# A change to a kernel

A Trainium2 kernel in raw Bass. Each change is traced through the code before it is run; then its result is given, and at the end why.

## The inputs

From the reference program:

~~~python
D_MODEL = 1024
BATCH = 1
SEQ = 128
DEPTH = 2
DEC_BATCH = 1
DEC_SEQ = 512
PAST_LEN = 128
GRID_W = 64
ROPE_BASE = 10000.0
NORM_EPS = 1e-6
NEG_INF = -1e30
QBLOCK = 128
N_BRANCH = 4
BRANCH_W = 256
RET_H = 4
RET_DK = 64
RET_DV = 64
RET_CHUNK = 128
WIN_HQ = 4
WIN_HKV = 2
WIN_HD = 64
WINDOW = 128
WIN_BLOCK = 128
DIFF_H = 4
DIFF_D = 32
DIFF_DV = 2 * DIFF_D
MLA_H = 4
MLA_NOPE = 64
MLA_ROPE = 32
MLA_V = 64
MLA_QRANK = 256
MLA_KVRANK = 128
D_FF = 2816
CONV_W = 3
IN_SPLITS = (RET_H * RET_DK, RET_H * RET_DK, RET_H * RET_DV, RET_H * RET_DV, WIN_HQ * WIN_HD, WIN_HKV * WIN_HD, WIN_HKV * WIN_HD, DIFF_H * 2 * DIFF_D, DIFF_H * 2 * DIFF_D, DIFF_H * DIFF_DV, MLA_QRANK, MLA_KVRANK, MLA_ROPE)
IN_WIDTH = sum(IN_SPLITS)
kernel_name = 'hybrid_diffusion_step'
~~~

The reference program's inputs, by name, type and shape:

~~~text
x_prompt: float32 [1, 128, 1024]
x_sample: float32 [1, 512, 1024]
state_ret: float32 [1, 2, 2, 4, 64, 64]
cache_win_k: float32 [1, 2, 128, 2, 64]
cache_win_v: float32 [1, 2, 128, 2, 64]
cache_diff_k: float32 [1, 2, 128, 4, 64]
cache_diff_v: float32 [1, 2, 128, 4, 64]
cache_mla_ckv: float32 [1, 2, 128, 128]
cache_mla_krope: float32 [1, 2, 128, 32]
c: float32 [1, 1024]
c_ctx: float32 [1024]
w_mod: float32 [2, 1024, 6144]
b_mod: float32 [2, 6144]
g_mix: float32 [2, 1024]
w_in: float32 [2, 1024, 2720]
ret_decay: float32 [2, 2, 4]
win_sink: float32 [2, 4]
diff_lambda: float32 [2, 4, 32]
g_diff: float32 [2, 64]
g_mla_q: float32 [2, 256]
w_mla_uq: float32 [2, 256, 384]
g_mla_kv: float32 [2, 128]
w_mla_ukv: float32 [2, 128, 512]
w_branch: float32 [2, 4, 256, 1024]
w_gate: float32 [2, 1024, 4096]
b_gate: float32 [2, 4096]
w_out: float32 [2, 1024, 1024]
g_ffn: float32 [2, 1024]
w_up: float32 [2, 1024, 5632]
b_up: float32 [2, 5632]
w_conv: float32 [2, 3, 5632]
b_conv: float32 [2, 5632]
w_down: float32 [2, 2816, 1024]
g_final: float32 [1024]
~~~

## The kernel

This version passes the check below. Parts that the changes do not touch are left out, as marked.

~~~python
import math
from contextlib import ExitStack
import numpy as np
import concourse.bass as bass
from concourse import mybir
F32 = mybir.dt.float32
F32R = mybir.dt.float32r
ACT = mybir.ActivationFunctionType
ALU = mybir.AluOpType
AX = mybir.AxisListType
P = 128
D = 1024
KD = D // P
# ... lines 14 to 16 left out
TOK = CTX + LAT
T = TOK // P
NL = LAT // P
HALF = TOK // 2
# ... lines 21 to 27 left out
BW = 256
# ... lines 29 to 31 left out
BANK = 512
# ... lines 33 to 36 left out
G_COLS = [(0, 512), (512, 512), (1024, 512), (1536, 512), (2304, 336), (2048, 336)]
# ... lines 38 to 56 left out
    at, where = 0, {}
# ... lines 58 to 89 left out
MOD_ORDER = [i for p in range(4) for i in (p, p + 4)] + list(range(8, 24))
PAIR_AT = {(g, dh, kh): 4 * g + 2 * dh + kh for g in range(2) for dh in range(2) for kh in range(2)}
def weight_units(li):
    mod = iter(MOD_ORDER[8 if li else 0:])
# ... lines 94 to 104 left out
    for kind, i in MLP:
# ... lines 106 to 110 left out
TURN_BANK = {"in": ((2, 3), (1, 4), (3, 5), (6, 7), (4, 5)), "ffn": ((2, 3), (0, 1), (4, 5), (2, 3), (6, 7))}
# ... lines 112 to 121 left out
RAW = 3
WS = 2
EARLY_HOME = {("mod", 1): RAW, ("mod", 5): RAW + 1, ("mod", 3): RAW + 2, ("mod", 7): RAW + 3}
def unit_homes():
    homes, ring = [], 0
    for kind, i, _, li in UNITS:
# ... lines 128 to 133 left out
HOME = unit_homes()
SPLIT_KEYS = [(kind, i) for kind, i, split, _ in LAYER_UNITS[0] if split]
assert SPLIT_KEYS == [(kind, i) for kind, i, split, _ in LAYER_UNITS[1] if split]
N_SPLIT = len(SPLIT_KEYS)
# ... lines 138 to 156 left out
    kind, i, _, li = UNITS[u]
    return 2 if kind == "up" or kind == "in" and i[0] == 5 or first_block(kind, i, li) is not None else 1
def loaded_count(u):
    return 16 * sum(unit_loads(v) for v in range(u + 1) if HOME[v] == HOME[u])
# ... lines 161 to 171 left out
def fill_order(br):
    n, at = br - 1, (8, 14, 18)[br - 1]
    gate = lambda c: ("gate", 16 * n + c)
    branch = lambda c: ("branch", 16 * n + c)
    mod, row = (lambda k: ("mod", at + k)), (lambda k: ("mod_row", at + k))
# ... lines 177 to 220 left out
def build(nc, a, outs):
# ... lines 222 to 224 left out
    with ctx:
        slab = nc.alloc_sbuf_tensor("slab", [P, (nc.sbuf_usable_end - 1344) // 4], F32)
        top = [1536]
        def at(name, shape, dtype=F32, offset=None):
            size = int(np.prod(shape[1:])) * 4
            if offset is None:
                offset = top[0]
                top[0] += (size + 31) // 32 * 32
            assert offset + size <= nc.sbuf_usable_end - 64, (name, offset + size)
            return nc.alloc_sbuf_tensor_at(name, shape, dtype, offset=offset)
# ... lines 235 to 237 left out
        h_hi, h_lo = at("h_hi", [P, KD, TOK], F32R), at("h_lo", [P, KD, TOK], F32R)
# ... lines 239 to 244 left out
        vcol = at("vcol", [P, 317])
        mcol = at("mcol", [P, 64])
        cond = at("cond", [P, 16])
        cond_c = at("cond_c", [P, KD, 34])
        mod = at("mod", [P, 48, 2])
# ... lines 250 to 269 left out
        BASE = (top[0] + 511) // 512 * 512
        Z0, Z1, TMP, PR, PTR, OR, FM, OTR = (BASE + b for b in (0, 10240, 20480, 26624, 36864, 41984, 47104, 69632))
# ... lines 272 to 282 left out
        probs = at("probs", [P, 4, TOK], offset=PR)
        probs_x = at("probs_x", [P, 2, TOK], offset=FM + 15488)
        probs_t = at("probs_t", [P, 2, T, P], offset=PTR)
        probs_u = {br: at(f"probs_u{br}", [P, 2, T, P], offset=o) for br, o in ((1, FM + 11264), (2, Z0), (3, Z1))}
# ... lines 287 to 292 left out
        sq_kv = at("sq_kv", [P, T, P], offset=PTR)
# ... lines 294 to 300 stand in the diff
        state_c = at("state_c", [P, 4, 64], offset=PR + 8192)
        wq_t, wk_t = at("wq_t", [P, 2, TOK], offset=FM), at("wk_t", [P, 2, KEYS], offset=FM + 5120)
        dq_t, dk_t = at("dq_t", [P, 2, TOK], offset=FM), at("dk_t", [P, 2, KEYS], offset=FM + 5120)
        dq_x = at("dq_x", [P, 2, TOK], offset=Z0 + 5120)
        mq_n, mk_n = at("mq_n", [P, 2, TOK], offset=FM), at("mk_n", [P, 2, KEYS], offset=FM + 10240)
        qr_t, qr_x, kr_t = at("qr_t", [P, TOK], offset=FM + 5120), at("qr_x", [P, TOK], offset=FM + 7680), at("kr_t", [P, KEYS], offset=FM + 16384)
        cq_t, ckv_t = at("cq_t", [P, 2, TOK], offset=PR), at("ckv_t", [P, KEYS], offset=PR + 5120)
# ... lines 308 to 356 left out
        ps = ctx.enter_context(nc.psum_tensor("ps", [P, 8 * BANK], F32))
        def state_of(r, n):
            return state0[:, r] if n == (0, NL - 1)[r] else states[:, r, n]
        def bank(b, lo=0, hi=BANK):
            return ps[:, b * BANK + lo:b * BANK + hi]
# ... lines 362 to 371 left out
        def row_cols(t):
            return slice(t * P, t * P + P)
        def tok2(b):
            return ps[:, b * BANK:(b + 2) * BANK].rearrange("p (a n) -> p a n", a=2)[:, :, 0:HALF]
# ... lines 376 to 378 left out
        class Signal:
            def __init__(self, name, per_layer=1):
                self.sem, self.per = ctx.enter_context(nc.semaphore(name)), per_layer
        raw_loaded = [Signal(f"raw_loaded{i}") for i in range(RAW + len(EARLY_HOME))]
        hi_done, lo_done, lo_vec = Signal("w_high_ready", N_SPLIT), Signal("w_low_ready"), Signal("w_low_by_vector")
# ... lines 384 to 392 stand in the diff
        ahead_done = Signal("modulation_ahead", 4)
        mvec_t, mvec_done = Signal("mod_vectors_transposed"), Signal("mod_vectors_ready")
        mod_done, scl_done = Signal("mod_ready", 20), Signal("scale_ready", 5)
        squared, rms_done, rstd_done, xn_done = Signal("row_squares"), Signal("row_rms"), Signal("row_rstd"), Signal("row_normed")
        t1_act = Signal("modulated_by_scalar")
        turn_mm, t1_done, hh_done, h_done = Signal("normed_turned"), Signal("modulated"), Signal("h_high"), Signal("h_ready")
# ... lines 399 to 402 left out
        b_mm, b_read, acc_sum = Signal("branch_chunk_product", 48), Signal("branch_chunk_gated", 48), Signal("gated_sum", 32)
# ... lines 404 to 410 stand in the diff
        ro_mm, ro_done = Signal("ret_out_product", T), Signal("ret_out_ready", T)
# ... lines 412 to 444 left out
        def counts(li):
            def now(sig, k):
                assert k > 0
                return li * sig.per + k
            return now
# ... lines 450 to 455 left out
        def query(br, t, h, m):
# ... lines 457 to 459 left out
            if br == 2:
                p0 = 64 * (h % 2) + 32 * m
                return dq_t[p0:p0 + 32, h // 2, cols]
            return None
        def keys(br, h, m, k0, n):
            if br == 1:
                return wk_t[64 * (h % 2):64 * (h % 2) + 64, h // 2, k0:k0 + n]
            if br == 2:
                p0 = 64 * (h % 2) + 32 * m
# ... lines 469 to 515 left out
        def unit_source(kind, i, li):
            one = slice(li, li + 1)
            cut = lambda ap: ap.rearrange("l (k p) n -> p (l k) n", p=P)
            if first_block(kind, i, li) is not None:
                b = first_block(kind, i, li)
                src = a["w_mod"][one].rearrange("l (k p) (s n) -> p (l k) s n", p=P, s=6)
# ... lines 522 to 536 left out
            if kind == "up":
                src = a["w_up"][one].rearrange("l (k p) (s f) -> p (l k) s f", p=P, s=2)
# ... lines 539 to 562 left out
        def parts_released(s):
# ... lines 564 to 571 left out
            if kind == "out":
                return (out_mm, T * (i[0] + 1)) if i[1] else (out_half, i[0] + 1)
# ... lines 574 to 581 stand in the diff
            load(rows[48:56, 0, :], vec("g_mix"))
            load(rows[56:64, 0, :], vec("g_ffn"))
            load(rows[64:96, 0, :], vec("b_gate"))
            load(rows[0:44, 1, :], vec("b_up"))
            load(rows[44:88, 1, :], vec("b_conv"))
            load(rows[88:89, 1, :].rearrange("p (a d) -> p a d", a=2), a["g_diff"][one].unsqueeze(1).to_broadcast([1, 2, 64]))
            load(rows[0:44, 2, :], taps(0))
            load(rows[44:88, 2, :], taps(1))
            load(rows[0:44, 3, :], taps(2))
        @block.sync
        def _(sp):
            def load_small(li):
                one = slice(li, li + 1)
                loads = [0]
                def load(dst, src):
                    loads[0] += 1
                    sp.dma_start(dst, src).then_inc(small.sem, 16)
# ... lines 599 to 612 left out
            sp.dma_start(const[:, 0:P], a["const"][:, 0:P]).then_inc(const_in.sem, 16)
            sp.dma_start(crow[0:8, :], a["c_ctx"].rearrange("(k p) -> k p", p=P)).then_inc(const_in.sem, 16)
            sp.dma_start(crow[8:16, :], a["c"].rearrange("b (k p) -> (b k) p", p=P)).then_inc(const_in.sem, 16)
            def load_start():
                sp.dma_start(x[:, 0:1, :], a["x_prompt"].rearrange("b p d -> p b d")).then_inc(start_loaded[0].sem, 16)
# ... lines 618 to 624 stand in the diff
                for kind, i, _, wl in LAYER_UNITS[li]:
                    u = UNIT_AT[wl, kind, i]
                    if li == 0 and (kind, i) == ("gate", (0, 0)):
                        load_small(0)
                        sp.dma_start(const[:, P:n_const], a["const"][:, P:n_const]).then_inc(tables_in.sem, 16)
                    if li + 1 < DEPTH and (kind, i) == ("up", 8):
                        sp.wait_ge(up_mm.sem, now(up_mm, 2))
                        load_rows(sp, li + 1)
                        load_small(li + 1)
                    src, k, n = unit_source(kind, i, wl)
                    dst = raw[HOME[u]][:, 0:k * n].rearrange("p (k n) -> p k n", k=k)
# ... lines 636 to 641 stand in the diff
                        elif unit_loads(u) == 2:
                            (c0, width), d0 = LAST_COLS[part], part * LAST_COLS[0][1]
                            src = a["w_in"][wl:wl + 1, i[1] * 512:(i[1] + 1) * 512, c0:c0 + width].rearrange("l (k p) n -> p (l k) n", p=P)
# ... lines 645 to 650 stand in the diff
                sp.wait_ge(y_done.sem, t + 1)
                dst = y_prompt.rearrange("b p d -> p b d") if t == 0 else y_sample[:, (t - 1) * P:t * P, :].rearrange("b p d -> p b d")
                sp.dma_start(dst, y_tm[:, t:t + 1, :]).then_inc(y_out.sem, 16)
            for half in range(2):
                cols = slice(half * BANK, half * BANK + BANK)
                sp.wait_ge(y_done.sem, T + half)
                sp.dma_start(y_sample[:, (NL - 1) * P:NL * P, cols].rearrange("b p d -> p b d"), y_tm[:, T - 1:T, cols]).then_inc(y_out.sem, 16)
# ... lines 658 to 663 stand in the diff
                    u = split_at(li, s)
                    n = unit_cols(u) // 2 if s in (1, HALF_BY_VECTOR) else unit_cols(u)
                    pool.wait_ge(hi_done.sem, now(hi_done, s + 1))
                    for c0 in range(0, n, 512):
                        c1 = min(n, c0 + 512)
                        ins = nc.gpsimd.tensor_tensor(w_lo[part_slot(li, s)][:, c0:c1], raw[HOME[u]][:, c0:c1], w_hi[part_slot(li, s)][:, c0:c1].bitcast(F32), ALU.subtract)
                    ins.then_inc(lo_done.sem, 1)
        @block.tensor
        def _(pe):
            mm, tr = nc.tensor.matmul, nc.tensor.transpose
            pe.wait_ge(const_in.sem, 48)
            tr(bank(7, 0, 16), crow[:, :], ident[0:16, 0:16]).then_inc(cond_t.sem, 1)
            def turn_vectors(b):
                for s, (n, c0) in enumerate(((96, 0), (89, 96), (88, 185), (44, 273))):
                    last = tr(bank(b, c0, c0 + n), rows[0:n, s, :], ident[0:n, 0:n])
                last.then_inc(vec_t.sem, 1)
            pe.wait_ge(cond_done.sem, 2)
            pe.wait_ge(made.sem, 4)
            for li in range(DEPTH):
                now = counts(li)
                def raw_unit(kind, i=0, layer=li):
                    u = UNIT_AT[layer, kind, i]
                    pe.wait_ge(raw_loaded[HOME[u]].sem, loaded_count(u))
                    _, k, n = unit_shape[u]
                    return raw[HOME[u]][:, 0:k * n].rearrange("p (k n) -> p k n", k=k)
                def split_unit(kind, i, layer=li):
                    s = SPLIT_KEYS.index((kind, i))
                    for sig, count in low_ready(layer, s):
                        pe.wait_ge(sig.sem, count)
                    _, k, n = unit_shape[split_at(layer, s)]
                    return [w[part_slot(layer, s)][:, 0:k * n].rearrange("p (k n) -> p k n", k=k) for w in (w_hi, w_lo)]
# ... lines 695 to 708 left out
                def mod_rows(layer, i, c0):
                    w = raw_unit("mod", i, layer)
                    for k in range(KD):
                        turns = w[:, k, :].rearrange("p (b g j) -> p g b j", g=4, j=32)
                        for g in range(4):
                            last = mm(ps[32 * g:32 * g + 32, c0:c0 + 64].rearrange("p (b j) -> p b j", j=32),
# ... lines 715 to 718 left out
                def mod_pair(p):
                    pe.wait_ge(mod_done.sem, now(mod_done, p))
                    mod_rows(0, p, pair_col(p))
                    mod_rows(0, p + 4, pair_col(p) + 64)
                def mod_first(b):
                    if b:
# ... lines 725 to 731 stand in the diff
                    if n % 4 < 2:
# ... lines 733 to 739 left out
                def mod_transpose(i):
                    pe.wait_ge(row_done.sem, now(row_done, i - 7))
                    pe.wait_ge(mod_done.sem, now(mod_done, i - 4))
                    for m in range(2):
                        c0 = mod_t_col(i) + 2 * m
# ... lines 745 to 752 stand in the diff
                        if k == 0:
                            pe.wait_ge(xn_done.sem, t + 1)
                        last = tr(bank(5, t * P, t * P + P), xn0[:, t, k * P:(k + 1) * P], ident)
                    last.then_inc(turn_mm.sem, 1)
                def turn_rows(layer, which, t):
                    pe.wait_ge(xn_done.sem, ROW_BASE[layer, which] + t + 1)
# ... lines 759 to 761 left out
                    if which == "in" and t == 3:
                        pe.wait_ge(x_down.sem, counts(layer - 1)(x_down, n_down))
                    if which == "ffn" and t == 4:
                        pe.wait_ge(x_out.sem, counts(layer)(x_out, 2 * T))
# ... lines 766 to 768 left out
                def first_product(turns):
                    n = G_COLS[0][1]
                    w_hl = [None, None]
                    for half, tiles in FIRST_SWEEPS:
                        if w_hl[half] is None:
                            w_hl[half] = split_unit("in", (0, half))
                        for t in tiles:
                            if half == 0:
                                pe.wait_ge(h_done.sem, TURN_BASE[li, "in"] + t + 1)
                            for k4 in range(4):
                                k = 4 * half + k4
                                for q, (xi, wi) in enumerate(((0, 0), (0, 1), (1, 0))):
                                    last = mm(bank(t, 0, n), (h_hi, h_lo)[xi][:, k, row_cols(t)], w_hl[half][wi][:, k4, :],
# ... lines 782 to 784 left out
                            elif t == T - 1:
# ... lines 786 to 791 stand in the diff
                        if (g, half) == (0, 0):
                            pe.wait_ge(lo_vec.sem, 1)
                            w_hl = [w[part_slot(li, 0)][:].rearrange("p (k n) -> p k n", k=4) for w in (w_hi, w_lo)]
                        else:
                            w_hl = split_unit("in", (g, half))
                        sweep = 4 if half == 0 else 3 if g == 0 else 0
# ... lines 798 to 805 stand in the diff
                            if k == 0 and g in (1, 4) and b < 2:
# ... lines 807 to 811 left out
                            for q, (xi, wi) in enumerate(((0, 0), (0, 1), (1, 0))):
                                last = mm(bank(b, 0, n), (h_hi, h_lo)[xi][:, k, t * P:(t + 1) * P], w_hl[wi][:, k4, :],
# ... lines 814 to 844 left out
                def gate_chunk(q, ks=range(KD)):
                    n, m, half = chunk_at(q)
                    w_hl = split_unit("gate", (n, m // 2))
# ... lines 848 to 853 left out
                def branch_chunk(q):
# ... lines 855 to 858 left out
                    if n == 0:
                        high = w0_hi[:, :, m * P:(m + 1) * P]
                    elif n == 1:
                        high = w1_hi[0][:, :, m * P:(m + 1) * P] if m < 4 else w1_hi[m - 3][:]
                    else:
                        high = w2_hi[m // 2][:, :, m % 2 * P:(m % 2 + 1) * P]
                    w_hl = [high, w3_lo[:, :, m * P:(m + 1) * P]]
# ... lines 866 to 876 left out
                def attention(br, ahead=None):
                    head0 = 4 * T * (br - 1)
                    for i in range(STEPS):
# ... lines 880 to 890 left out
                        if i < 4 * T and br == 2:
# ... lines 892 to 897 left out
                            for col, k0, n, crossed in ranges:
                                for m2 in range(2):
                                    p0 = 64 * ((h + crossed) % 2) + 32 * m2
# ... lines 901 to 905 left out
                        if i < 4 * T and br == 3 and i % 2 == 0:
# ... lines 907 to 918 left out
                            for col, k0, n, crossed in ranges:
                                for odd in range(2):
                                    p0 = 32 * ((h + odd + 2 * crossed) % 4)
# ... lines 922 to 945 left out
                        if LAG <= i < 4 * T + LAG:
# ... lines 947 to 955 left out
                            for j in range(nb):
                                at_ = ps[:, TAIL:TAIL + P] if j == 4 else bank(pt_bank(br, a_), j * P, j * P + P)
                                last = tr(at_, prob(m)[:, j * P:(j + 1) * P], ident)
                            last.then_inc(pt_mm.sem, 1)
# ... lines 960 to 978 stand in the diff
                        pe.wait_ge(t1_done.sem, TURN_BASE[li, "in"] + 4)
                        turn_vectors(7)
                    first_product({(0, 2): lambda: turn_rows(li, "in", 3), (1, 0): lambda: turn_rows(li, "in", 4), (0, 4): turn_rest})
                    pe.wait_ge(vec_done.sem, now(vec_done, 1))
# ... lines 983 to 986 left out
                fill(("gate", 0))
# ... lines 988 to 994 stand in the diff
                        last = tr(bank(2 + t % 2, j * P, j * P + P), z[0][:, t, j * P:(j + 1) * P], ident)
                    last.then_inc(rt_mm.sem, 1)
                fill(("gate", 1))
                for t in range(T):
# ... lines 999 to 1001 left out
                        pe.wait_ge(vc_done.sem, now(vc_done, 1 + t))
# ... lines 1003 to 1016 stand in the diff
                            for j in range(2):
                                last = mm(bank(2 * (t % 2) + odd, j * P, j * P + P), rqk[64 * odd:64 * odd + 64, 2 + j, t * P:(t + 1) * P],
                                          rqk[64 * odd:64 * odd + 64, j, t * P:(t + 1) * P], start=True, stop=True)
# ... lines 1020 to 1051 left out
                for r in range(3):
# ... lines 1053 to 1055 left out
                    for t in range(T + (r == 2)):
                        if r == 2:
                            src = z[0][:, t, 256:384] if t < T else cache[:, 0:128]
                        else:
                            src = z[0][:, t, r * P:(r + 1) * P]
# ... lines 1061 to 1079 left out
                for r in range(4):
# ... lines 1081 to 1084 left out
                    for t in range(T + (r >= 2)):
                        src = z[0][:, t, r * P:(r + 1) * P] if t < T else cache[:, 256 + (r - 2) * P:256 + (r - 1) * P]
# ... lines 1087 to 1212 left out
                def out_sweep(dh, kh, tiles):
                    w_hl = split_unit("out", (dh, kh))
# ... lines 1215 to 1237 left out
                def up_tile(j):
                    w_hl = split_unit("up", j)
# ... lines 1240 to 1254 left out
                def first_up(j, tokens):
                    w_hl = split_unit("up", j)
# ... lines 1257 to 1272 left out
                def down_sweep(g, dh, kh, tiles, ks=None):
# ... lines 1274 to 1276 left out
                    w_hl = split_unit("down", (g, dh, kh))
                    ups = min(FFT, j0 + nj + AHEAD)
                    for t in tiles:
# ... lines 1280 to 1284 left out
                        if kh == 0 and dh == 1 and t >= 3 and (g, 0, 1) in PAIR_AT and li + 1 < DEPTH:
                            sig, count = ahead_read(li + 1, PAIR_AT[g, 0, 1])
                            pe.wait_ge(sig.sem, count)
                            pe.wait_ge(mvec_done.sem, counts(li + 1)(mvec_done, 1))
                        at_ = row_cols(t)
                        for k4 in ks:
# ... lines 1291 to 1294 left out
                            for q, (xi, wi) in enumerate(((0, 0), (0, 1), (1, 0))):
                                last = mm(bank(b), (a_hi, a_lo)[xi][:, sl, at_], w_hl[wi][:, k4, :],
# ... lines 1297 to 1300 left out
                            last.then_inc(down_half.sem, 1)
# ... lines 1302 to 1308 stand in the diff
                        for kh_, tiles in SWEEPS if kh else ():
# ... lines 1310 to 1330 left out
        def _(sc):
# ... lines 1332 to 1342 left out
            for li in range(DEPTH):
# ... lines 1344 to 1377 left out
                def row_rms(which, t, junk):
# ... lines 1379 to 1385 left out
                    src = x[:, t, :] if which == "end" else x[:, t, :].rearrange("p (k n) -> p k n", k=KD)
# ... lines 1387 to 1396 left out
                def row_modulated(which, t):
# ... lines 1398 to 1401 left out
                    for k in range(KD // 2):
                        src = bank(TURN_BANK[which][t][k // 4], k % 4 * P, k % 4 * P + P)
                        ins = act_(hn[:, t % 2, k * P:(k + 1) * P], src, ACT.Identity, scale=scl[:, i, k, w:w + 1], bias=mod[:, 24 * i + k, w:w + 1])
                    ins.then_inc(t1_act.sem, 1)
                def row_high(which, t):
                    sc.wait_ge(t1_done.sem, TURN_BASE[li, which] + t + 1)
                    sc.wait_ge(t1_act.sem, ROW_BASE[li, which] - T + t + 1)
                    act_(h_hi[:, :, row_cols(t)], hn[:, t % 2, :].rearrange("p (k n) -> p k n", k=KD), ACT.Copy).then_inc(hh_done.sem, 1)
# ... lines 1410 to 1440 left out
                def mixer_norm():
                    if li:
# ... lines 1443 to 1454 stand in the diff
                            round_unit()
                def take_z(g, tiles=range(T)):
                    n, b0 = G_COLS[g][1], Z_BASE[g]
                    for t in tiles:
                        sc.wait_ge(z_mm.sem, now(z_mm, T * g + t + 1))
                        b = (b0 + t) % 8
                        if g >= 4:
                            first, rest = ((z[1][:, t, 256:512], z5[:, t, 0:80]), (z[1][:, t, 0:256], z5[:, t, 80:160]))[g - 4]
                            act_(first, bank(b, 0, 256), ACT.Copy)
                            act_(rest, bank(b, 256, n), ACT.Copy).then_inc(z_done.sem, 1)
                            continue
                        act_(z[{1: 1}.get(g, 0)][:, t, :], bank(b, 0, n), ACT.Copy).then_inc(z_done.sem, 1)
                def store(dst, src):
                    sc.dma_start(dst, src).then_inc(cache_out.sem, 16)
# ... lines 1469 to 1474 left out
                def take_heads(br, t):
                    sc.wait_ge(pv_mm.sem, now(pv_mm, 2 * (T * (br - 1) + t + 1)))
                    src = bank(6, 0, BW).rearrange("p (k n) -> p k n", k=2)
                    if br == 2:
                        act_(o_sq[:, :, t * P:(t + 1) * P], src, ACT.Square)
                    act_(o_t[br % 2][:, :, t * P:(t + 1) * P], src, ACT.Copy).then_inc(oev_done.sem, 1)
# ... lines 1481 to 1484 left out
                def take_gate(q):
# ... lines 1486 to 1489 left out
                    dst = gs[:, q % 4, :] if n else acc[:, m, half * HALF:(half + 1) * HALF]
# ... lines 1491 to 1562 left out
                round_unit()
                take_z(1)
# ... lines 1565 to 1574 stand in the diff
                    for j in range(2):
                        store(o_state[0, one, r, 2 * j:2 * j + 2].rearrange("l e d v -> (l e d) v"), state_c[:, 2 * r + j, :])
# ... lines 1577 to 1580 left out
                for t in range(T):
# ... lines 1582 to 1585 left out
                    src = bank(4 + t % 2, 0, BW).rearrange("p (k n) -> p k n", k=2)
                    act_(ret_sq[:, :, t * P:(t + 1) * P], src, ACT.Square)
                    act_(o_t[0][:, :, t * P:(t + 1) * P], src, ACT.Copy).then_inc(ro_done.sem, 1)
                round_unit()
                sc.wait_ge(branch_loaded.sem, now(branch_loaded, 16))
                act_(w0_hi[:].rearrange("p k n -> p (k n)"), w_br[:].rearrange("p k n -> p (k n)"), ACT.Copy).then_inc(w0_high.sem, 1)
# ... lines 1592 to 1599 left out
                for r in range(3):
# ... lines 1601 to 1606 left out
                    else:
                        act_(wq_t[:, r, :], bank((4, 0)[r], 0, TOK), ACT.Copy).then_inc(qk_done.sem, 1)
# ... lines 1609 to 1734 left out
                for kind, j in MLP:
# ... lines 1736 to 1749 left out
                    if kind == "up":
# ... lines 1751 to 1759 left out
                        act_(a_hi[:, j % ACT_SLOTS, CTX:TOK], act[:, 1 + CTX:1 + TOK], ACT.Copy).then_inc(ah_done.sem, 1)
# ... lines 1761 to 1775 left out
        def _(ve):
            V = nc.vector
            tt, ts, stt = V.tensor_tensor, V.tensor_scalar, V.scalar_tensor_tensor
            V.memset(ones[:], 1.0).then_inc(made.sem, 1)
            V.memset(eps_c[:], EPS).then_inc(made.sem, 1)
            V.memset(lam_init[:], LAM0).then_inc(made.sem, 1)
            V.memset(cond_c[:], 0.0).then_inc(made.sem, 1)
            ve.wait_ge(made.sem, 4)
            ve.wait_ge(cond_t.sem, 1)
            V.tensor_copy(cond[:], bank(7, 0, 16)).then_inc(cond_raw.sem, 1)
# ... lines 1786 to 1790 left out
            V.tensor_copy(cond_c[:, :, 2:4], cond_k).then_inc(cond_done.sem, 1)
# ... lines 1792 to 1798 stand in the diff
            def row_rstd(n, t):
                ve.wait_ge(rms_done.sem, n)
                V.reciprocal(st5[:, 1, t:t + 1], st5[:, 0, t:t + 1]).then_inc(rstd_done.sem, 1)
            for li in range(DEPTH):
                now = counts(li)
                def take_mod(i):
                    ve.wait_ge(mod_t.sem, now(mod_t, i - 7))
                    c0 = mod_t_col(i)
                    tt(mod[:, 2 * i:2 * i + 2, :], ps[:, c0:c0 + 4].rearrange("p (m w) -> p m w", m=2),
                       vcol[:, BMOD + 2 * i:BMOD + 2 * i + 2].unsqueeze(2).to_broadcast([P, 2, 2]), ALU.add).then_inc(mod_done.sem, 1)
                def take_direct(i):
                    ve.wait_ge(mod_mm.sem, now(mod_mm, i + 1))
                    V.transpose(mod_turned[:, 2:4, :].rearrange("p b r -> p (b r)"), ps[:, mod_col(i):mod_col(i) + 64]).then_inc(vstep.sem, 1)
                    ve.wait_ge(vstep.sem, step())
                    tt(mod[:, 2 * i:2 * i + 2, :], mod_turned[:, 2:4, 0:2],
                       vcol[:, BMOD + 2 * i:BMOD + 2 * i + 2].unsqueeze(2).to_broadcast([P, 2, 2]), ALU.add).then_inc(mod_done.sem, 1)
                def take_ahead(n):
                    ve.wait_ge(mvec_done.sem, li + 2)
                    ve.wait_ge(mod_mm.sem, counts(li + 1)(mod_mm, n + 1))
                    c0, i, half = ahead_col(n), MOD_ORDER[n], slice(2 * (n % 2), 2 * (n % 2) + 2)
                    V.transpose(mod_turned[:, half, :].rearrange("p b r -> p (b r)"), ps[:, c0:c0 + 64]).then_inc(vstep.sem, 1)
                    ve.wait_ge(vstep.sem, step())
                    sig, count = ahead_read(li + 1, n)
                    tt(mod[:, 2 * i:2 * i + 2, :], mod_turned[:, half, 0:2],
                       mcol[:, 2 * i:2 * i + 2].unsqueeze(2).to_broadcast([P, 2, 2]), ALU.add).then_inc(sig.sem, 1)
# ... lines 1824 to 1827 left out
                def take_pair(p):
                    ve.wait_ge(mvec_done.sem, 1)
# ... lines 1830 to 1862 left out
                def row_modulated(layer, which, t):
# ... lines 1864 to 1867 left out
                    for k in range(KD // 2, KD):
                        src = bank(TURN_BANK[which][t][k // 4], k % 4 * P, k % 4 * P + P)
# ... lines 1870 to 1913 left out
                def low_weights(key, c0, c1, layer):
                    s = SPLIT_KEYS.index(key)
                    u = split_at(layer, s)
                    ve.wait_ge(*(first_high.sem, 1) if (layer, s, c0) == (0, 0, 0) else (hi_done.sem, counts(layer)(hi_done, s + 1)))
                    tt(w_lo[part_slot(layer, s)][:, c0:c1], raw[HOME[u]][:, c0:c1], w_hi[part_slot(layer, s)][:, c0:c1].bitcast(F32), ALU.subtract)\
# ... lines 1919 to 1935 stand in the diff
                    channel_modulated(1)
                    low_weights(("in", (0, 0)), 512, 2048, 0)
                    for k in range(2, KD + 1):
# ... lines 1939 to 1944 left out
                        if k == 4:
                            low_weights(("in", (0, 1)), 0, 2048, 0)
# ... lines 1947 to 2078 left out
                ts(vcol[:, GDIFF:GDIFF + 1], vcol[:, GDIFF:GDIFF + 1], one_minus[:], None, ALU.mult).then_inc(vstep.sem, 1)
# ... lines 2080 to 2089 left out
                def centre(ap, n):
                    V.tensor_reduce(st5[:, 0, 0:n], ap, AX.X, ALU.add).then_inc(vstep.sem, 1)
# ... lines 2092 to 2095 left out
                def centre_values(t):
                    ve.wait_ge(z_done.sem, now(z_done, T + t + 1))
# ... lines 2098 to 2106 stand in the diff
                keys_decayed(1)
                centre(state0[:].rearrange("p r j d -> p (r j) d"), 4)
                for t in range(1, T):
# ... lines 2110 to 2115 stand in the diff
                V.tensor_copy(state_c[:].rearrange("p c d -> p (c d)"), bank(4, 0, 256)).then_inc(st_out.sem, 1)
                for r in range(2):
# ... lines 2118 to 2127 left out
                for t in range(T):
                    ve.wait_ge(rs_mm.sem, now(rs_mm, t + 1))
                    if t >= 2:
                        ve.wait_ge(ro_mm.sem, now(ro_mm, t - 1))
# ... lines 2132 to 2138 stand in the diff
                    stt(ret_g[:, :, t * P:(t + 1) * P], ret_g[:, :, t * P:(t + 1) * P], 1.0, bank(6, 0, BW).rearrange("p (k n) -> p k n", k=2),
                        ALU.add, ALU.mult).then_inc(rg_done.sem, 1)
                def widen(rec):
                    V.reciprocal(st5[:, 3, :], st5[:, 2, :]).then_inc(vstep.sem, 1)
                    ve.wait_ge(vstep.sem, step())
                    return V.tensor_copy(rec[:].rearrange("p a j d -> p (a j) d"), st5[:, 3, :].unsqueeze(2).to_broadcast([P, 4 * T, 64]))
# ... lines 2145 to 2158 left out
                V.tensor_copy(flat(o0_hi[:]), flat(o_t[0][:])).then_inc(o0_high.sem, 1)
# ... lines 2160 to 2348 left out
~~~

## The check

Each version is built for the chip and then run in the instruction-level simulator with its race detector on. The run must end, and the outputs must be finite and agree with the reference within bounds. A version can fail by a data race, a semaphore race, a deadlock, NaN or inf, wrong values, a read of memory that it has not written, or a refusal by the build. The simulator fills memory that was never written with NaN and refuses most reads of bytes that still belong to an earlier tile.

## Change 1, to the kernel above

~~~diff
--- before.py
+++ after.py
@@ -294,7 +294,7 @@
         rqk = at("rqk", [P, 4, TOK], offset=FM)
         dmask = at("dmask", [P, 4, P], offset=FM + 10240)
         qdec = at("qdec", [P, 4, P], offset=FM + 12288)
-        kd = at("kd", [P, 2, 8, 64], offset=FM + 14336)
+        kd = [at(f"kd{t}", [P, 8, 64], offset=FM + 14336 + 2048 * t if t < 2 else PR + 2048 * (t - 2)) for t in range(T)]
         states = at("states", [P, 2, NL, 2, 64], offset=FM + 18432)
         st_dec = at("st_dec", [P, 2, 4, P], offset=PR)
         q_dec = at("q_dec", [P, 2, 4, P], offset=PR + 4096)
@@ -384,9 +384,10 @@
         half_mm = Signal("in_first_half", 6)
         N_ROWS, N_SMALL = 10, 15
         rows_in, small = Signal("rows_loaded", 16 * N_ROWS), Signal("small_loaded", 16 * N_SMALL)
+        first_rows, first_piece = Signal("first_rows_loaded"), Signal("first_w_piece_loaded")
+        first_mod, first_scale, first_high = (Signal(n) for n in ("first_mod_ready", "first_scale_ready", "first_w_high_ready"))
         start_loaded = [Signal(f"start_loaded{t}") for t in range(T)]
         const_in, tables_in, made = Signal("const_loaded"), Signal("tables_loaded"), Signal("constants_made")
-        first_mod, first_scale, first_high = (Signal(n) for n in ("first_mod_ready", "first_scale_ready", "first_w_high_ready"))
         cond_t, cond_raw, cond_sig, cond_done = (Signal(n) for n in ("cond_t", "cond_raw", "cond_sigmoid", "cond_ready"))
         vec_t, vec_done = Signal("vectors_transposed"), Signal("vectors_ready")
         mod_mm, (row_done, mod_t) = Signal("mod_product", 24), (Signal(n, DIRECT_MOD - 8) for n in ("mod_row_ready", "mod_transposed"))
@@ -404,7 +405,7 @@
         cache_out = Signal("cache_written", 16 * 10)
         tab_arg, tab_exp = Signal("decay_arguments", 2), Signal("decay_exponents", 2)
         kdec_done, dmask_done = Signal("key_decay_ready"), Signal("decay_mask_ready")
-        rt_mm, rt_done = Signal("ret_transposed", T), Signal("ret_qk_ready", T)
+        rt_mm, rt_even, rt_odd = Signal("ret_transposed", T), Signal("ret_qk_even_ready", 3), Signal("ret_qk_odd_ready", 2)
         kd_done, u_mm = Signal("keys_decayed", T), Signal("state_products", T)
         st_out, s_done = Signal("context_state"), Signal("states_ready")
         rs_mm, rst_done = Signal("ret_scores", T), Signal("ret_decayed", 2 * T)
@@ -574,8 +575,9 @@
             return up_mm, i + 1
         def load_rows(issuer, li):
             one = slice(li, li + 1)
+            landed = rows_in if li else first_rows
             def load(dst, src):
-                issuer.dma_start(dst, src).then_inc(rows_in.sem, 16)
+                issuer.dma_start(dst, src).then_inc(landed.sem, 16)
             vec = lambda n: a[n][one].rearrange("l (k p) -> (l k) p", p=P)
             taps = lambda w: a["w_conv"][one, w:w + 1].rearrange("l w (k p) -> (l w k) p", p=P)
             load(rows[0:48, 0, :], vec("b_mod"))
@@ -618,7 +620,6 @@
                 for t in range(1, T):
                     sp.dma_start(x[:, t:t + 1, :], a["x_sample"][:, (t - 1) * P:t * P, :].rearrange("b p d -> p b d")).then_inc(start_loaded[t].sem, 16)
             load_start()
-            load_rows(sp, 0)
             for li in range(DEPTH):
                 now = counts(li)
                 one = slice(li, li + 1)
@@ -636,6 +637,10 @@
                     if unit_before(u) is not None:
                         for sig, count in raw_released(unit_before(u)):
                             sp.wait_ge(sig.sem, count)
+                    if li == 0 and (kind, i) == ("in", (0, 0)):
+                        sp.dma_start(dst[:, 0:1, :], src[:, 0:1, :]).then_inc(first_piece.sem, 16)
+                        first_rest = (dst[:, 1:4, :], src[:, 1:4, :], raw_loaded[HOME[u]])
+                        continue
                     for part in range(unit_loads(u)):
                         if kind == "up" or first_block(kind, i, wl) is not None:
                             sp.dma_start(dst[:, :, part * P:(part + 1) * P], src[:, :, part]).then_inc(raw_loaded[HOME[u]].sem, 16)
@@ -645,6 +650,8 @@
                             sp.dma_start(dst[:, :, d0:d0 + width], src).then_inc(raw_loaded[HOME[u]].sem, 16)
                         else:
                             sp.dma_start(dst, src).then_inc(raw_loaded[HOME[u]].sem, 16)
+                    if wl == 0 and (kind, i) == ("mod", 4):
+                        sp.dma_start(first_rest[0], first_rest[1]).then_inc(first_rest[2].sem, 16)
             sp.wait_ge(up_mm.sem, DEPTH * up_mm.per)
             sp.dma_start(g_fin[:], a["g_final"].unsqueeze(0).to_broadcast([P, D])).then_inc(gfin.sem, 16)
             for t in range(T - 1):
@@ -658,6 +665,7 @@
             sp.wait_ge(y_out.sem, 16 * (T + 1))
         @block.gpsimd
         def _(pool):
+            load_rows(pool, 0)
             for li in range(DEPTH):
                 now = counts(li)
                 for s in range(2 if li == 0 else 1, N_SPLIT):
@@ -725,7 +733,6 @@
                         pe.wait_ge(first_mod.sem, 1)
                     mod_rows(0, 4 * b, pair_col(0) + 64 * b)
                 def keep_warm(n):
-                    pe.wait_ge(xn_done.sem, 1)
                     for _ in range(n):
                         mm(bank(4), ident, xn0[:, 0, 0:BANK], start=True, stop=True)
                 def mod_ahead(n, g):
@@ -745,8 +752,6 @@
                         last = mm(ps[:, c0:c0 + 2], mod_row[:, i % 2, m * P:(m + 1) * P], c("fold", 0, 2), start=True, stop=True)
                     last.then_inc(mod_t.sem, 1)
                 def turn_channels(k):
-                    if k == 0:
-                        pe.wait_ge(vec_done.sem, 1)
                     if k:
                         pe.wait_ge(t1_done.sem, k)
                     for t in range(T):
@@ -786,6 +791,19 @@
                                 last.then_inc(half_mm.sem, 1)
                             if (half, t) in turns:
                                 turns[half, t]()
+                def first_channels(k, w_hl, behind):
+                    pe.wait_ge(hh_done.sem, k + 1)
+                    for q, (xi, wi) in enumerate(((0, 0), (0, 1), (1, 0))):
+                        if q == 0 and k:
+                            pe.wait_ge(hi_done.sem, 1)
+                        if q == 1 and k:
+                            split_unit("in", (0, 0))
+                        if q == 2:
+                            pe.wait_ge(h_done.sem, k + 1)
+                        for t in range(T):
+                            mm(bank(t, 0, G_COLS[0][1]), (h_hi, h_lo)[xi][:, k, row_cols(t)], w_hl[wi][:, k, :], start=k == 0 and q == 0, stop=False)
+                        if (k, ("high", "low")[q % 2]) in behind and q < 2:
+                            behind[k, ("high", "low")[q]]()
                 def in_product(g, between=None, behind=()):
                     n, base = G_COLS[g][1], Z_BASE[g]
                     for half in range(2):
@@ -798,8 +816,12 @@
                         steps = [(k4, t) for k4 in range(sweep) for t in range(T)] + [(k4, t) for t in range(T) for k4 in range(sweep, 4)]
                         for k4, t in steps:
                             k = 4 * half + k4
-                            if (g, k, t) == (0, 1, 0):
-                                split_unit("in", (0, 0))
+                            if g == 0 and k < 2:
+                                if t == 0:
+                                    first_channels(k, w_hl, behind)
+                                if (k, t) in behind:
+                                    behind[k, t]()
+                                continue
                             if g == 0 and t == 0:
                                 pe.wait_ge(h_done.sem, k + 1)
                             b = (base + t) % 8
@@ -960,19 +982,19 @@
                         for item in filling(br, i)[1:]:
                             fill(item)
                 if li == 0:
-                    pe.wait_ge(rows_in.sem, 16 * N_ROWS)
-                    turn_vectors(6)
+                    pe.wait_ge(first_rows.sem, 16 * N_ROWS)
+                    turn_vectors(2)
+                    turn_channels(0)
+                    mod_first(0)
                     keep_warm(1)
-                    mod_first(0)
-                    turn_channels(0)
-                    keep_warm(2)
                     turn_channels(1)
                     def behind_channel(k):
                         turn_channels(k + 2)
-                        if k in (0, 1, 3):
-                            mod_pair((1, 2, None, 3)[k])
+                        if k in (2, 3):
+                            mod_pair(k)
                     behind = {(k, 4): lambda k=k: behind_channel(k) for k in range(KD - 2)}
-                    behind[0, 0] = lambda: mod_first(1)
+                    behind[0, "high"] = lambda: mod_first(1)
+                    behind[1, "low"] = lambda: mod_pair(1)
                     in_product(0, behind=behind)
                 else:
                     def turn_rest():
@@ -988,7 +1010,8 @@
                 for t in range(T):
                     pe.wait_ge(z_done.sem, now(z_done, t + 1))
                     if t >= 2:
-                        pe.wait_ge(rt_done.sem, now(rt_done, t - 1))
+                        turned_out = (rt_even, rt_odd)[t % 2]
+                        pe.wait_ge(turned_out.sem, now(turned_out, t // 2))
                     else:
                         pe.wait_ge(z_done.sem, now(z_done, t + 3))
                     for j in range(4):
@@ -1003,14 +1026,15 @@
                     for r in range(2):
                         for h in range(4):
                             p0, c0 = 64 * (h % 2), 256 * (t % 2) + 128 * r + 64 * (h // 2)
-                            last = mm(ps[p0:p0 + 64, (4 + t // 2) * BANK + c0:(4 + t // 2) * BANK + c0 + 64], kd[:, t % 2, 4 * r + h, :],
+                            last = mm(ps[p0:p0 + 64, (4 + t // 2) * BANK + c0:(4 + t // 2) * BANK + c0 + 64], kd[t][:, 4 * r + h, :],
                                       z[1][:, t, 64 * h:64 * h + 64], start=True, stop=True)
                     last.then_inc(u_mm.sem, 1)
                 fill(("gate", 2))
                 for i in range(T + 1):
                     if i < T:
                         t = i
-                        pe.wait_ge(rt_done.sem, now(rt_done, T))
+                        pe.wait_ge(rt_even.sem, now(rt_even, 3))
+                        pe.wait_ge(rt_odd.sem, now(rt_odd, 2))
                         if t >= 2:
                             pe.wait_ge(rst_done.sem, now(rst_done, 2 * t - 2))
                         for odd in range(2):
@@ -1302,7 +1326,7 @@
                         if (g, dh) == (len(UP_GROUPS) - 1, 1) and li + 1 < DEPTH and (kh, t) in ((0, 3), (0, 4), (1, 4)):
                             turn_rows(li + 1, "in", {(0, 3): 0, (0, 4): 1, (1, 4): 2}[kh, t])
                 def turn_mod_vectors():
-                    pe.wait_ge(rows_in.sem, counts(li + 1)(rows_in, 16 * N_ROWS))
+                    pe.wait_ge(rows_in.sem, counts(li)(rows_in, 16 * N_ROWS))
                     tr(bank(7, 0, 64), rows[0:64, 0, :], ident[0:64, 0:64]).then_inc(mvec_t.sem, 1)
                 def down_tiles(g, dh, kh):
                     if (g, dh) == (len(UP_GROUPS) - 1, 1):
@@ -1443,12 +1467,13 @@
                         norm_rows("in")
                         return
                     u = split_at(0, 0)
-                    sc.wait_ge(raw_loaded[HOME[u]].sem, loaded_count(u))
+                    sc.wait_ge(first_piece.sem, 16)
                     act_(w_hi[part_slot(0, 0)][:, 0:BANK], raw[HOME[u]][:, 0:BANK], ACT.Copy).then_inc(first_high.sem, 1)
                     for k in range(KD):
                         sc.wait_ge(t1_done.sem, k + 1)
                         act_(h_hi[:, k, :], t1[:, k % 2, :], ACT.Copy).then_inc(hh_done.sem, 1)
                         if k == 0:
+                            sc.wait_ge(raw_loaded[HOME[u]].sem, loaded_count(u))
                             act_(w_hi[part_slot(0, 0)][:, BANK:2048], raw[HOME[u]][:, BANK:2048], ACT.Copy).then_inc(hi_done.sem, 1)
                             nxt[0] += 1
                         if k in (3, 6):
@@ -1565,10 +1590,9 @@
                 round_unit()
                 sc.wait_ge(x_stored.sem, now(x_stored, 16))
                 take_gate(0)
-                for t in range(T):
+                for t in range(0, T, 2):
                     sc.wait_ge(rt_mm.sem, now(rt_mm, t + 1))
-                    act_(rqk[:, :, t * P:(t + 1) * P], bank(2 + t % 2).rearrange("p (j n) -> p j n", j=4), ACT.Copy)\
-                        .then_inc(rt_done.sem, 1)
+                    act_(rqk[:, :, t * P:(t + 1) * P], bank(2).rearrange("p (j n) -> p j n", j=4), ACT.Copy).then_inc(rt_even.sem, 1)
                 take_gate(1)
                 sc.wait_ge(st_out.sem, now(st_out, 1))
                 for r in range(2):
@@ -1792,7 +1816,7 @@
             step = Steps()
             def take_vectors(li):
                 ve.wait_ge(vec_t.sem, counts(li)(vec_t, 1))
-                V.tensor_copy(vcol[:], bank(7 if li else 6, 0, 317)).then_inc(vec_done.sem, 1)
+                V.tensor_copy(vcol[:], bank(7 if li else 2, 0, 317)).then_inc(vec_done.sem, 1)
                 ve.wait_ge(vec_done.sem, counts(li)(vec_done, 1))
                 ts(vcol[:, BGATE:BGATE + 32], vcol[:, BGATE:BGATE + 32], 0.5, None, ALU.mult).then_inc(vstep.sem, 1)
                 ve.wait_ge(vstep.sem, step())
@@ -1919,17 +1943,16 @@
                         .then_inc(lo_vec.sem, 1)
                 def mixer_norm():
                     for t in range(T):
-                        if t == 4:
-                            take_vectors(0)
-                            V.tensor_copy(mcol[:], vcol[:, 0:64]).then_inc(mvec_done.sem, 1)
                         row_rstd(t + 1, t)
                         ve.wait_ge(start_loaded[t].sem, 16)
                         ve.wait_ge(rstd_done.sem, t + 1)
                         ts(xn0[:, t, :], x[:, t, :], st5[:, 1, t:t + 1], None, ALU.mult).then_inc(xn_done.sem, 1)
+                    take_vectors(0)
+                    V.tensor_copy(mcol[:], vcol[:, 0:64]).then_inc(mvec_done.sem, 1)
+                    low_weights(("in", (0, 0)), 0, 512, 0)
                     take_first(0)
                     ve.wait_ge(first_scale.sem, 1)
                     channel_modulated(0)
-                    low_weights(("in", (0, 0)), 0, 512, 0)
                     channel_low(0)
                     take_first(1)
                     ve.wait_ge(scl_done.sem, 1)
@@ -2098,9 +2121,7 @@
                     centre(z[1][:, t, 0:256].rearrange("p (h d) -> p h d", h=4), 4)
                 def keys_decayed(t):
                     ve.wait_ge(z_done.sem, now(z_done, t + 1))
-                    if t >= 2:
-                        ve.wait_ge(u_mm.sem, now(u_mm, t - 1))
-                    tt(kd[:, t % 2].rearrange("p (r h) d -> p r h d", r=2),
+                    tt(kd[t][:].rearrange("p (r h) d -> p r h d", r=2),
                        z[0][:, t, 256:512].rearrange("p (h d) -> p h d", h=4).unsqueeze(1).to_broadcast([P, 2, 4, 64]),
                        kdec[:].unsqueeze(3).to_broadcast([P, 2, 4, 64]), ALU.mult).then_inc(kd_done.sem, 1)
                 keys_decayed(0)
@@ -2110,6 +2131,10 @@
                     centre_values(t)
                 for t in range(2, T):
                     keys_decayed(t)
+                for t in range(1, T, 2):
+                    ve.wait_ge(rt_mm.sem, now(rt_mm, t + 1))
+                    V.tensor_copy(rqk[:, :, t * P:(t + 1) * P], bank(3).rearrange("p (j n) -> p j n", j=4)).then_inc(rt_odd.sem, 1)
+                ve.wait_ge(u_mm.sem, now(u_mm, 1))
                 centre_values(0)
                 u_at = lambda t, r: bank(4 + t // 2, 256 * (t % 2) + 128 * r, 256 * (t % 2) + 128 * r + 128).rearrange("p (j d) -> p j d", j=2)
                 ve.wait_ge(u_mm.sem, now(u_mm, T))
@@ -2132,7 +2157,8 @@
                     src = ps[:, 2 * (t % 2) * BANK:(2 * (t % 2) + 2) * BANK].rearrange("p (e n) -> p e n", e=2)[:, :, 0:256]
                     tt(st_dec[:, t % 2].rearrange("p (e j) n -> p e (j n)", e=2), src, dmask[:].rearrange("p (e j) n -> p e (j n)", e=2), ALU.mult)\
                         .then_inc(rst_done.sem, 1)
-                    ve.wait_ge(rt_done.sem, now(rt_done, t + 1))
+                    ready = (rt_even, rt_odd)[t % 2]
+                    ve.wait_ge(ready.sem, now(ready, t // 2 + 1))
                     tt(q_dec[:, t % 2].rearrange("p (r j) n -> p r j n", r=2), rqk[:, 0:2, t * P:(t + 1) * P].unsqueeze(1).to_broadcast([P, 2, 2, P]),
                        qdec[:].rearrange("p (r j) n -> p r j n", r=2), ALU.mult).then_inc(rst_done.sem, 1)
                     ve.wait_ge(rg_act.sem, now(rg_act, t + 1))
~~~

### Trace

**1. Hunks, in order.**
- `kd`: five tensors [P,8,64] (2048 B); t=0,1 at FM+14336, FM+16384; t=2,3,4 at PR, PR+2048, PR+4096.
- New signals `first_rows`, `first_piece`; `first_mod` line moved.
- `rt_done` split into `rt_even` (3 per layer), `rt_odd` (2).
- `load_rows` increments `first_rows` for li=0, `rows_in` otherwise.
- `load_rows(sp, 0)` removed.
- Unit ("in",(0,0)) of layer 0: slice k=0 on `first_piece`, then `continue`.
- Slices 1:4 issued after ("mod",4), on `raw_loaded`.
- `load_rows(pool, 0)` added.
- `keep_warm` loses the `xn_done` wait.
- `turn_channels` loses `pe.wait_ge(vec_done.sem, 1)`.
- New `first_channels`, banks 0..4.
- `in_product` sends g=0, k<2 there.
- PE start: `turn_vectors(2)`, `turn_channels(0)`, `mod_first(0)`, `keep_warm(1)`; `behind` rekeyed.
- Retention transposes wait on even/odd signals.
- State products read `kd[t]`.
- Scores wait on `rt_even` 3, `rt_odd` 2.
- `turn_mod_vectors` uses `counts(li)`.
- ScalarE waits on `first_piece`, later on `raw_loaded`.
- ScalarE copies only even tiles, bank 2.
- `take_vectors` reads bank 2 at li=0.
- VectorE `mixer_norm` reordered.
- `keys_decayed` loses its `u_mm` wait.
- VectorE copies odd tiles, bank 3; waits `u_mm` 1.
- `q_dec` waits on even/odd signals.

**2. Row loads.** Layer 0: ten loads bring `first_rows` to 160; PE waits 160. Layer 1 loads alone reach `rows_in`: 160, and `counts(0)(rows_in, 160)` = 160. Each wait equals the full total, so no partial count passes. The li≥1 `turn_vectors(7)` has no printed `rows_in` wait; it follows `turn_mod_vectors` on PE. Plain copies from GpSimd need no cast; the `g_diff` load repeats its source only. Counts agree.

**3. Split weight load.** `unit_loads` is 1 for ("in",(0,0)) unless `first_block` applies (left out). The deferred load gives that one 16, so `loaded_count(u)` holds. ScalarE's first copy reads `raw[...][:, 0:BANK]`, slice k=0 with n=512, after `first_piece` 16. The BANK:2048 copy waits on `loaded_count(u)`. VectorE's `low_weights(…, 0, 512)` waits on `first_high`; `(512, 2048)` on `hi_done` 1. Could another load share the semaphore while in flight? The next unit of that home waits on `raw_released`. If ("mod",4) came before ("in",(0,0)), `first_rest` would be unbound; the unit order is left out.

**4. Bank 2, write after read.** `turn_vectors(2)` writes columns 0:317 and increments `vec_t`. VectorE reads them in `take_vectors(0)`. The next printed writer is `first_channels(0)`, `bank(t…)` at t=2, after `hh_done` ≥ 1. Chain: `hh_done` 1 needs `t1_done` 1, which by its name comes from `channel_modulated(0)` (body left out). That follows `ve.wait_ge(vec_done.sem, …)` in `take_vectors(0)`. The copy has completed by then.

**5. The removed `vec_done` wait.** Before, vectors sat in bank 6 and the wait guarded `turn_channels(0)`. The printed target is `bank(5, t*P, t*P+P)`; t=4 gives columns 512:640, which is bank 6, columns 0:128. That explains the old wait. With vectors in bank 2, the overlap is gone. Keeping the wait would deadlock only if `take_vectors` needed these transposes; it does not, so removal is simply permitted. Does `mod_first(0)` or `mod_pair` write bank 2? `pair_col` is left out. `keep_warm(1)` reads `xn0[:, 0, …]` after `turn_channels(0)` waited `xn_done` up to 5; covered.

**6. Start-up progress.** VectorE: five norms, `take_vectors(0)` (needs `vec_t`), `low_weights` (needs `first_high`, DMA only), `take_first(0)` (needs `mod_first(0)`), `channel_modulated(0)`. PE: `turn_channels(0)` needs `xn_done` 5, given before any wait on PE beyond `cond_t`. `turn_channels(1)` needs `t1_done` 1. `in_product` waits `lo_vec` 1.
- k=0: `hh_done` 1; q=0 on banks 0..4 with `start=True`; `mod_first(1)` waits `first_mod` 1; q=1 reads `w_lo` slice 0 (`lo_vec` 1); q=2 waits `h_done` 1 from `channel_low(0)`, which precedes `take_first(1)`. `behind[0,4]` runs at step t=4.
- k=1: `hh_done` 2 needs `channel_modulated(1)`, after `take_first(1)`, after `mod_first(1)`, already issued. `hi_done` 1 precedes q=0; `split_unit` precedes q=1. q=2 waits `h_done` 2; `mod_pair(1)` is issued before it, earlier-or-equal relative to what VectorE can need at line 1939 (left out).
- `mod_pair(2)` moves from k=1 to k=2, after `turn_channels(4)`, which needs `t1_done` 4. Channels 4 and 5 need pair 2 (units of two columns), channel 3 needs pair 1. No cycle on the printed lines.
Keys: `("high","low")[q % 2]` at q=2 is blocked by `q < 2`. `behind=()` answers `in`. g=0 reaches `in_product` only at li=0. Each bank gets one `start` then accumulations: k=0,1 three products each, then k=2,3 by the old path.

**7. Retention transposes.** PE t=2 waits `rt_even` 1 (tile 0 out of bank 2), t=3 `rt_odd` 1 (tile 1, bank 3), t=4 `rt_even` 2 (tile 2). ScalarE reads only bank 2, VectorE only bank 3, so the bank-collision rule of the Trainium skill's "PSUM — Partial Sum Buffer" is met. `q_dec` waits t//2+1: t=0→even 1, t=3→odd 2, t=4→even 3. Is there a cycle? PE t=3 now waits on VectorE, which first runs `keys_decayed(0..4)` and `centre_values(1..4)`. These need `z_done` up to 10. ScalarE runs `take_z(1)` before its `rt_mm` waits, and the removed `u_mm` wait no longer ties VectorE to later PE work. ScalarE's `take_gate(1)` follows `rt_mm` 5, which needs `rt_odd` 1, reachable. The scores loop writes banks 0..3 after both totals.

**8. `rqk` at FM, new VectorE writer.** ScalarE's writes followed `sc.wait_ge(x_stored.sem, …)` and `rt_mm`. VectorE waits only on `rt_mm` t+1. Does `x_stored` guard FM? Its DMA is left out. VectorE tile 3 (`rt_mm` 4) follows PE's wait on `rt_even` 1, hence `x_stored`; tile 1 (`rt_mm` 2) has no such printed chain. The name and position before `take_gate(0)` suggest a guard for `acc`, but the lines do not settle it.

**9. `kd[2..4]` in PR.** kd2 and kd3 cover PR..PR+4096, the bytes of `st_dec`; kd4 covers the first half of `q_dec`. `state_c` at PR+8192 is clear of PR+6144. PE reads `kd[t]` up to `u_mm` 5; VectorE executes `ve.wait_ge(u_mm.sem, now(u_mm, T))` before writing `st_dec` or `q_dec`. Each `kd[t]` is written whole before `kd_done`. Who used PR earlier? Before layer 1, `probs` and `cq_t` of layer 0 had used it, long consumed through PE chains. Aliases of PR among lines 272–292 and 308–356 are left out. `keys_decayed(t)` waits `z_done` t+1, so `keys_decayed(2)` follows the whole g=0 product; `centre_values(4)` adds `z_done` 10. A rope temporary or gate buffer at PR could conflict, but none is printed.

**10. `centre_values(0)`.** The old `keys_decayed(2)` wait `u_mm` 1 ordered PE's read of `z[1][:, 0]` before centring. The added `ve.wait_ge(u_mm.sem, now(u_mm, 1))` restores it. The old wait on `u_mm` 3 guarded only slot reuse, which has gone.

**11. Weighing.** No fault follows from the printed lines. Open possibilities, ranked: a race on VectorE's tile-1 write to `rqk` (step 8), a race on an unprinted alias of PR (step 9), a bank-2 overlap through `pair_col` (step 5). The riskiest new access is `kd[2..4]` over `st_dec` and `q_dec`, closed by `ve.wait_ge(u_mm.sem, now(u_mm, T))`. The forecast is a pass, with a data race as the likeliest alternative.

Verdict before the run: it passes the check (chance of passing: 62 in 100).

### Result

The version passed the check. It also gave the right result on a Trainium2 chip.

## Why change 1 passed

A near version failed with a data race:

~~~text
RaceCondition: Single-core race (core 0)
WRITE(raw1_54) without proper synchronization with prior op WRITE(raw1_54) that updates raw_loaded1 to 432, but this WRITE only waited on raw_loaded1 >= 416. Both are SDMA packets (numbered per (queue, engine) ring, over the whole run, in the order their producers registered them): prior is packets on HWDGE queue of SP (qSPDynamicHW) engines 0,1,2,3,4,5,6,7,8,9,10,11,12,13,14,15 (#135 on engine 0); current is packets on HWDGE queue of SP (qSPDynamicHW) engines 0,1,2,3,4,5,6,7,8,9,10,11,12,13,14,15 (#136 on engine 0): same ring (engine 0), but no packet from #135 up to (not including) #136 carr [cut]
[cut]
~~~

From that version to this one:

~~~diff
--- before.py
+++ after.py
@@ -651,5 +651,5 @@
                         else:
                             sp.dma_start(dst, src).then_inc(raw_loaded[HOME[u]].sem, 16)
-                    if li == 0 and (kind, i) == ("mod", 4):
+                    if wl == 0 and (kind, i) == ("mod", 4):
                         sp.dma_start(first_rest[0], first_rest[1]).then_inc(first_rest[2].sem, 16)
             sp.wait_ge(up_mm.sem, DEPTH * up_mm.per)
@@ -795,4 +795,8 @@
                     pe.wait_ge(hh_done.sem, k + 1)
                     for q, (xi, wi) in enumerate(((0, 0), (0, 1), (1, 0))):
+                        if q == 0 and k:
+                            pe.wait_ge(hi_done.sem, 1)
+                        if q == 1 and k:
+                            split_unit("in", (0, 0))
                         if q == 2:
                             pe.wait_ge(h_done.sem, k + 1)
@@ -813,6 +817,4 @@
                         for k4, t in steps:
                             k = 4 * half + k4
-                            if (g, k, t) == (0, 1, 0):
-                                split_unit("in", (0, 0))
                             if g == 0 and k < 2:
                                 if t == 0:
~~~

The weak place is the deferred load `sp.dma_start(first_rest[0], first_rest[1])`. It must be issued once, because `loaded_count` allows unit ("in",(0,0)) a single 16 on `raw_loaded`.

The loop is `for kind, i, _, wl in LAYER_UNITS[li]`, so a unit's layer `wl` can differ from `li`. `MOD_ORDER[8 if li else 0:]` leaves the first eight entries, 4 among them, out of layer 1's list, and `take_ahead` consumes them during layer 0. So ("mod", 4) passes twice while `li == 0`. The test `wl == 0` fires only on the first pass.

With `li == 0` the old slices 1:4 are written into `raw` again, with no wait of their own. The message fits this: two consecutive SP writes to `raw1_54` (#135, #136), the first raising `raw_loaded1` to 432 (27 × 16), the second ordered only after 416 (26 × 16). The pair is likely layer 1's ("mod", 4) load and the repeat; the message does not name them.

The rule comes from the Trainium skill's "DMA: Bandwidth & Descriptors": one queue does not order two DMAs' writes, a wait on the full completion count does. The message agrees. The near version on a chip: not run.

The trace in hindsight. The forecast was right. Steps 4, 7, 9 and 10 closed real risks, but step 3 took "The deferred load gives that one 16" as given and never asked how often ("mod", 4) comes round; `wl == 0` is what makes it once. Step 11 therefore did not list this load.

Step 9 infers wrongly: "waits `z_done` t+1, so `keys_decayed(2)` follows the whole g=0 product". A count of 3 covers tiles 0 to 2; the order comes from the earlier `centre_values(4)` wait for 10.

Steps 3 to 6, 8 and 9 rested on left-out lines. The run shows `first_rest` bound and no cycle; the detector reported no race on `rqk`, PR or bank 2.

To carry over. When a one-off DMA is hung on a key inside a loop over load units, count how many trips meet its condition, above all where the list for one layer also carries units of the next. A repeat writes a reused buffer with no wait and adds an uncounted 16 to its semaphore.
